# A change to a kernel

A Trainium2 kernel in Tile. Each change is traced through the code before it is run; then its result is given, and at the end why.

## The inputs

From the reference program:

~~~python
D_MODEL = 1024
BATCH = 1
SEQ = 512
DEPTH = 1
DEC_BATCH = 8
DEC_SEQ = 16
PAST_LEN = 256
CHUNK = 64
SB_HEADS = 6
SB_DIM = 64
SB_WIDTH = SB_HEADS * SB_DIM
SB_BLOCK = 128
POOL_WINDOWS = (2, 4, 8, 16)
POOL_GROUPS = 4
POOL_GDIM = 64
POOL_WIDTH = POOL_GROUPS * POOL_GDIM
POOL_HIST = max(POOL_WINDOWS) - 1
GLA_HEADS = 4
GLA_DK = 96
GLA_DV = 96
GLA_KW = GLA_HEADS * GLA_DK
GLA_VW = GLA_HEADS * GLA_DV
GLA_RANK = 16
GLA_TAU = 16.0
N_BRANCH = 3
MEM_LEN = 256
X_HEADS = 4
X_DIM = D_MODEL // X_HEADS
FF = -(-8 * D_MODEL // (3 * 256)) * 256
EPS = 1e-6
IN_SPLITS = (SB_WIDTH, SB_WIDTH, SB_WIDTH, POOL_WIDTH, GLA_KW, GLA_KW, GLA_VW, GLA_VW, GLA_RANK, D_MODEL, D_MODEL, D_MODEL)
IN_WIDTH = 3 * SB_WIDTH + POOL_WIDTH + 2 * GLA_KW + 2 * GLA_VW + GLA_RANK + N_BRANCH * D_MODEL
kernel_name = 'stickbreak_pool_gla_hybrid_stream_step'
~~~

The reference program's inputs, by name, type and shape:

~~~text
x_prompt: float32 [1, 512, 1024]
x_sample: float32 [8, 16, 1024]
mem_prompt: float32 [1, 256, 1024]
cache_sb_k: float32 [1, 8, 256, 6, 64]
cache_sb_v: float32 [1, 8, 256, 6, 64]
state_pool: float32 [1, 8, 15, 256]
state_gla: float32 [1, 8, 4, 96, 96]
cache_mem_k: float32 [1, 8, 256, 4, 256]
cache_mem_v: float32 [1, 8, 256, 4, 256]
w_in: float32 [1, 1024, 6032]
w_gla_a2: float32 [1, 16, 384]
b_gla_a: float32 [1, 384]
gla_norm: float32 [1, 384]
w_pool: float32 [1, 4, 64, 64]
pool_scale: float32 [1, 256]
w_branch_a: float32 [1, 384, 1024]
w_branch_b: float32 [1, 256, 1024]
w_branch_c: float32 [1, 384, 1024]
w_mix_out: float32 [1, 1024, 1024]
mem_norm: float32 [1, 1024]
w_xq: float32 [1, 1024, 1024]
w_xk: float32 [1, 1024, 1024]
w_xv: float32 [1, 1024, 1024]
w_xo: float32 [1, 1024, 1024]
w_ffn_in: float32 [1, 1024, 5632]
w_ffn_out: float32 [1, 2816, 1024]
norm_mix_pre: float32 [1, 1024]
norm_mix_post: float32 [1, 1024]
norm_x_pre: float32 [1, 1024]
norm_x_post: float32 [1, 1024]
norm_ffn_pre: float32 [1, 1024]
norm_ffn_post: float32 [1, 1024]
~~~

## The kernel

This version passes the check below. Parts that the changes do not touch are left out, as marked.

~~~python
from contextlib import ExitStack
import concourse.bass as bass
import concourse.tile as tile
from concourse import bass_utils, mybir
from concourse.masks import make_identity
from concourse._compat import with_exitstack
F32 = mybir.dt.float32
F32R = mybir.dt.float32r
BF16 = mybir.dt.bfloat16
U32 = mybir.dt.uint32
AF = mybir.ActivationFunctionType
ALU = mybir.AluOpType
AX = mybir.AxisListType
P = 128
D = 1024
KT = 8
NT = 5
TOK = 640
HALF = 320
PARTS = ((0, 384), (384, 256))
NB = 8
EPS = 1e-6
SBW = 384
GW = 384
FF = 2816
# ... lines 26 to 37 left out
):
# ... lines 39 to 49 left out
    va = sbp.tile([P, NT, SBW], F32, name="va")
    p0 = open_pool("p0", "right")
    nc.scalar.preload_act_table_set("natural_log_exp_and_others")
    def bank(shape, tag="z", name="ps"):
        bufs = {"g": 2, "t": 2, "z": 2, "o": 2}[tag]
        return psum.tile(shape, F32, tag=tag, bufs=bufs, name=name)
# ... lines 56 to 80 left out
    def load_w8(w2d, cols, name, eng=None):
        return [load_w(w2d, 0, 4, cols, name + "a", eng), load_w(w2d, 4, 4, cols, name + "b", eng)]
    def load_w512(w2d, c0, cw, name):
        return [load_w(w2d, 2 * j, 2, [(c0, cw)], f"{name}{j}") for j in range(4)]
    def products(ps, todo, late, mid=None):
# ... lines 86 to 94 left out
    def gemm_nat(ps, xh, xl, t0, slots, c0, cw, late=None, mid=None):
        todo = []
        for wh, wl, k0, nk in slots:
            for kk in range(nk):
                k = k0 + kk
                ah, al = xh[:, k, t0:t0 + P], xl[:, k, t0:t0 + P]
                bh, bl = wh[:, kk, c0:c0 + cw], wl[:, kk, c0:c0 + cw]
                todo.append(((ah, bh), (ah, bl), (al, bh)))
        products(ps, todo, late, mid)
    def gemm_T(ps, slots, c0, xh, xl, t0, n, late=None):
# ... lines 105 to 112 left out
    def split(h, l, src):
        nc.scalar.copy(h, src)
        nc.vector.tensor_tensor(l, src, h.bitcast(F32), ALU.subtract)
# ... lines 116 to 132 left out
        nc.scalar.activation(junk, src, AF.Square, accum_out=ss)
        return rstd_of(ss, 1, D)
    def gain_tile(pool, g, tag, bufs=1):
# ... lines 136 to 148 left out
        for b, tp in enumerate(tps):
            split(dst_h[:, 4 * b:4 * b + 4, t0:t0 + P], dst_l[:, 4 * b:4 * b + 4, t0:t0 + P], tp)
    def normed(wpool, src, gain, bufs=2, xn=None):
# ... lines 152 to 163 left out
    def norm_T(wpool, src, gain, dst_h, dst_l, t0, bufs=2):
# ... lines 165 to 167 left out
    ident = const.tile([P, P], F32, name="ident")
# ... lines 169 to 178 left out
    hT_h = hpool.tile([P, KT, TOK], F32R, tag="th", name="hT_h")
    hT_l = hpool.tile([P, KT, TOK], F32R, tag="tl", name="hT_l")
    w_in2 = w_in[0]
    widths = [276] * 5 + [278] * 2
    def load_nat(c, raw=False):
        p0_, p1_ = sum(widths[:c]), sum(widths[:c + 1])
        cols, o = [], 0
        for w0_, wn in ((768, 384), (1408, 768), (2944, 16), (2176, 768)):
            lo, hi = max(o, p0_), min(o + wn, p1_)
            if lo < hi:
                cols.append((w0_ + lo - o, hi - lo))
# ... lines 190 to 192 left out
        return load_w8(w_in2, cols, f"n{c}")
    xts = [p0.tile([P, D], F32, tag="xt", bufs=3, name="xt") for i in range(NT)]
# ... lines 195 to 199 left out
    for i in range(2, NT):
# ... lines 201 to 205 left out
    for i in range(NT):
        xn = p0.tile([P, D], F32, tag="xn", bufs=3, name="xn")
# ... lines 208 to 233 left out
    seg = tmpc.tile([P, NB, 16], F32, name="seg")
    nc.gpsimd.memset(seg, 1.0)
    sel(seg, [[-16, NB], [0, 16]], 0, 1)
    sel(seg, [[16, NB], [0, 16]], 15, -1)
# ... lines 238 to 244 left out
    bmask = const.tile([P, NB], F32, name="bmask")
    nc.vector.tensor_copy(bmask, seg[:, :, 0])
    tmpc.release()
    gmask = const.tile([P, 2, NB], F32, name="gmask")
    nc.gpsimd.memset(gmask, 1.0)
    sel(gmask, [[128, 2], [-32, NB]], 0, 1)
    sel(gmask, [[-128, 2], [32, NB]], 31, -1)
# ... lines 252 to 271 left out
    qk_nat = natc.tile([P, NT, 2 * GW], F32, name="qk_nat")
    vg_nat = natc.tile([P, NT, 2 * GW], F32, name="vg_nat")
    lr_nat = natc.tile([P, NT, 16], F32, name="lr_nat")
    oa_h = oab.tile([P, 3, TOK], F32R, name="oa_h")
    oa_l = oab.tile([P, 3, TOK], F32R, name="oa_l")
# ... lines 277 to 285 left out
    for g, w in enumerate((2, 4, 8, 16)):
        f, r = g // 2, (g % 2) * 64
        nc.gpsimd.memset(rc[r:r + 64, f, :], 1.0 / w)
        for p_ in range(w - 1):
            nc.gpsimd.memset(rc[r:r + 64, f, p_:p_ + 1], 1.0 / (p_ + 1))
    w_in2 = w_in[0]
    regions = ((0, 384, va), (384, 1152, qk_nat), (1152, 1168, lr_nat), (1168, 1936, vg_nat))
    def nat_unit(c, ws, i, late=None):
        p0_, p1_ = sum(widths[:c]), sum(widths[:c + 1])
        ps = bank([P, p1_ - p0_], "g", "ps_n")
        gemm_nat(ps, hT_h, hT_l, i * P, ws, 0, p1_ - p0_, late)
        for r0, r1, dst in regions:
            lo, hi = max(r0, p0_), min(r1, p1_)
            if lo < hi:
                nc.scalar.copy(dst[:, i, lo - r0:hi - r0], ps[:, lo - p0_:hi - p0_])
    def proj_nat(c):
        ws = load_nat(c)
        for i in range(NT):
            nat_unit(c, ws, i)
    for c, i in ((0, 0), (0, 1), (1, 0), (1, 1), (0, 2), (1, 2), (0, 3), (1, 3), (0, 4), (1, 4)):
        nat_unit(c, (w_n0, w_n1)[c], i, 1 if i < 2 else None)
    U_p = poolw.tile([P, 2, 527], F32, name="U_p")
    U_s = poolw.tile([P, 2, NB, 31], F32, name="U_s")
    usc = poolw.tile([P, 2, P], F32, name="usc")
    nc.gpsimd.memset(U_p[:, :, 0:15], 0.0)
    hist = poolw.tile([NB * 15, 256], F32, name="hist")
    nc.sync.dma_start(hist, state_pool[0].rearrange("b j c -> (b j) c"))
    for f in range(2):
        tp = bank([P, P], "t", "tp_h")
        nc.tensor.transpose(tp[:, 0:120], hist[:, f * P:(f + 1) * P], ident[:120, :120])
        nc.vector.tensor_copy(U_s[:, f, :, 0:15], tp[:, 0:120].rearrange("p (b j) -> p b j", j=15))
    ws = load_w8(w_in2, [(1152, 256)], "u")
    for f in range(2):
        for half in range(2):
            ps = bank([P, HALF], "g", "ps_u")
            gemm_T(ps, ws, f * P, hT_h, hT_l, half * HALF, HALF)
            if half == 0:
                nc.scalar.copy(U_p[:, f, 15:335], ps)
            else:
                nc.scalar.copy(U_p[:, f, 335:527], ps[:, 0:192])
                nc.scalar.copy(usc[:, f, :], ps[:, 192:320])
# ... lines 327 to 329 left out
    A_s = poolw.tile([P, 2, NB, 31], F32, name="A_s")
    B_s = poolw.tile([P, 2, NB, 31], F32, name="B_s")
# ... lines 332 to 363 left out
    for t_i in range(2):
        un = poolw.tile([P, 256], F32, tag="un", bufs=2, name="un")
        tp = bank([P, 256], "t", "tp_u")
        for f in range(2):
            src = U_p[:, f, 399:527] if t_i == 0 else usc[:, f, :]
            nc.tensor.transpose(tp[:, f * P:(f + 1) * P], src, ident)
# ... lines 370 to 372 left out
        else:
            for b in range(NB):
                nc.sync.dma_start(pool_s[0, b], un[16 * b + 1:16 * b + 16, :])
    for c in range(3):
        ws = load_w8(w_in2, [(c * 256, 256)], f"qk{c}")
        for f in range(2):
            ft = 2 * c + f
            for half in range(2):
                ps = bank([P, HALF], "g", "ps_qk")
                gemm_T(ps, ws, f * P, hT_h, hT_l, half * HALF, HALF)
                dst = qkT[:, ft, half * HALF:(half + 1) * HALF]
                if ft < 3:
                    nc.scalar.mul(dst, ps, 0.125)
                else:
                    nc.any.tensor_copy(dst, ps)
    for i in range(NT):
        tp = bank([P, SBW], "t", "tp_k")
        for p_ in range(3):
            nc.tensor.transpose(tp[:, p_ * P:(p_ + 1) * P], qkT[:, 3 + p_, i * P:(i + 1) * P], ident)
        kst = poolw.tile([P, SBW], F32, tag="kst", bufs=2, name="kst")
        nc.any.tensor_copy(kst, tp)
        if i < 4:
            nc.sync.dma_start(sbk_p[0, 0, i * P:(i + 1) * P].rearrange("t h d -> t (h d)"), kst)
            nc.sync.dma_start(sbv_p[0, 0, i * P:(i + 1) * P].rearrange("t h d -> t (h d)"), va[:, i, :])
        else:
            nc.sync.dma_start(sbk_s[0].rearrange("b t h d -> (b t) (h d)"), kst)
            nc.sync.dma_start(sbv_s[0].rearrange("b t h d -> (b t) (h d)"), va[:, i, :])
    poolw.release()
    sbw = open_pool("sbw", "right")
    def softplus(z, n):
        t = sbw.tile([P, 512], F32, tag="t", bufs=3, name="sp")[:, 0:n]
# ... lines 404 to 408 left out
    def stick(z, t, m, n):
        w = sbw.tile([P, 512], F32, tag="w", bufs=3, name="w")[:, 0:m * n]
# ... lines 411 to 416 left out
    wTs, oacc = {}, {}
# ... lines 418 to 423 left out
    class PromptUnit:
        def __init__(self, i, ev, od):
            self.i, self.n, self.hs = i, (i + 1) * P, (ev, od)
        def scores(self):
            i, n = self.i, self.n
            m = len(self.hs[0])
            zs = [bank([P, 512], "z", "z")[:, 0:m * n] for _ in range(2)]
            for j in range(m):
                for r in range(2):
                    p_, rs = self.hs[r][j] // 2, slice(64 * r, 64 * r + 64)
                    nc.tensor.matmul(zs[r][:, j * n:(j + 1) * n], qkT[rs, p_, i * P:(i + 1) * P],
                                     qkT[rs, 3 + p_, 0:n], start=True, stop=True)
            self.w = []
            for z in zs:
# ... lines 438 to 440 left out
                mask_diag(w, i, m, n)
                self.w.append(w)
        def turn(self):
            for r, w in enumerate(self.w):
                hs = self.hs[r]
                tp = bank([P, 512], "t", "tp_w")
                for k in range(len(hs) * (self.i + 1)):
                    nc.tensor.transpose(tp[:, k * P:(k + 1) * P], w[:, k * P:(k + 1) * P], ident)
                wT = sbw.tile([P, 512], F32, tag="wT", bufs=2, name="wT")
                if r:
                    nc.scalar.copy(wT[:, 0:len(hs) * self.n], tp[:, 0:len(hs) * self.n])
                else:
                    nc.vector.tensor_copy(wT[:, 0:len(hs) * self.n], tp[:, 0:len(hs) * self.n])
                for j, h in enumerate(hs):
# ... lines 455 to 480 stand in the diff
            for half in range(2):
                tp = bank([P, 2, 2, P], "t", "tp_kc")
                for j in range(2):
                    for t_ in range(2):
                        nc.tensor.transpose(tp[:, j, t_, :], self.kn[:, 2 * half + j, t_, :], ident)
                if half:
                    nc.scalar.copy(kt[:, 2:4, 0:256], tp.rearrange("p j t k -> p j (t k)"))
                else:
                    nc.vector.tensor_copy(kt[:, 0:2, 0:256], tp.rearrange("p j t k -> p j (t k)"))
            nc.gpsimd.tensor_copy(kt[:, :, 256:272],
                                  qkT[:, 3 + p_, 512 + 64 * g:576 + 64 * g].rearrange("p (j q) -> p j q", q=16))
            self.bdq = bdq = sbw.tile([P, 4, 32], F32, tag="bdq", bufs=2, name="bdq")
            nc.gpsimd.memset(bdq, 0.0)
            for r in range(2):
                rs = slice(64 * r, 64 * r + 64)
# ... lines 496 to 502 stand in the diff
            t = softplus(z, 272)
            nc.vector.tensor_tensor(t[:, 256:272], t[:, 256:272], smask, ALU.mult)
            self.w = w = stick(z, t, 1, 272)
            nc.vector.copy_predicated(w[:, 256:272], invm.bitcast(U32), zero16)
            self.we = we = sbw.tile([P, NB, 16], F32, tag="we", bufs=2, name="we")
            nc.vector.tensor_tensor(we, w[:, None, 256:272].broadcast_to([P, NB, 16]),
                                    gmask[:, self.g, :, None].broadcast_to([P, NB, 16]), ALU.mult)
        def turn(self):
            tp = bank([P, 3, P], "t", "tp_ws")
            for k in range(2):
                nc.tensor.transpose(tp[:, k, :], self.w[:, k * P:(k + 1) * P], ident)
            nc.tensor.transpose(tp[:, 2, :], self.we.rearrange("p b k -> p (b k)"), ident)
            self.wT = sbw.tile([P, 3, P], F32, tag="wT", bufs=2, name="wTs")
            nc.vector.tensor_copy(self.wT, tp)
        def out(self):
            po = bank([P, P], "g", "pos")
            nc.tensor.matmul(po, self.wT[:, 2, :], va[:, 4, self.p_ * P:(self.p_ + 1) * P], start=True, stop=False)
            for k in range(2):
                for j in range(4):
                    js = slice(32 * j, 32 * j + 32)
                    nc.tensor.matmul(po[js, :], self.wT[:, k, js], self.vn[:, j, k, :], start=False, stop=(k == 1))
            self.on = sbw.tile([P, P], F32, tag="on", bufs=1, name="on")
            nc.scalar.copy(self.on, po)
        def back(self):
            po = bank([P, P], "g", "tp_on")
            nc.tensor.transpose(po, self.on, ident)
            pv = po.rearrange("p (j r q) -> p j r q", r=2, q=16)
            for r in range(2):
                rs = slice(64 * r, 64 * r + 64)
                cs = slice(512 + 64 * self.g, 576 + 64 * self.g)
                split(oa_h[rs, self.p_, cs].rearrange("p (j q) -> p j q", q=16),
                      oa_l[rs, self.p_, cs].rearrange("p (j q) -> p j q", q=16), pv[rs, :, r, :])
    invm = const.tile([P, 16], F32, name="invm")
    nc.vector.tensor_scalar(invm, smask, -1.0, 1.0, ALU.mult, ALU.add)
    zero16 = const.tile([P, 16], F32, name="zero16")
    nc.gpsimd.memset(zero16, 0.0)
# ... lines 539 to 561 stand in the diff
                    ws[c] = load_nat(c)
# ... lines 563 to 575 stand in the diff
    mrg = mrgp.tile([P, KT, TOK], F32, name="mrg")
    brp = open_pool("brp", "right")
    glw = open_pool("glw", "right")
    S = None
    def gla_prep(i):
        sample = i == 4
        qT = glw.tile([96, 4, P], F32, tag="qT", bufs=2, name="qT")
        kT = glw.tile([96, 4, P], F32, tag="kT", bufs=2, name="kT")
        tp = bank([96, 4, P], "t", "tp_q")
        for h in range(4):
            nc.tensor.transpose(tp[:, h, :], qk_nat[:, i, h * 96:(h + 1) * 96], ident)
        nc.scalar.mul(qT, tp, 96 ** -0.5)
        tp = bank([96, 4, P], "t", "tp_k")
        for h in range(4):
            nc.tensor.transpose(tp[:, h, :], qk_nat[:, i, GW + h * 96:GW + (h + 1) * 96], ident)
        nc.scalar.copy(kT, tp)
        tp = bank([16, P], "t", "tp_lr")
        nc.tensor.transpose(tp, lr_nat[:, i, :], ident)
        lrT = glw.tile([17, P], F32, tag="lrT", name="lrT")
        nc.gpsimd.memset(lrT, 1.0)
        nc.scalar.copy(lrT[0:16, :], tp)
# ... lines 597 to 608 left out
        nc.scalar.copy(bT, pb)
        E = glw.tile([96, 4, P], F32, tag="E", bufs=2, name="E")
# ... lines 611 to 616 left out
        eL = glw.tile([96, 4, NB], F32, tag="eL", bufs=2, name="eL")
# ... lines 618 to 621 left out
        nc.vector.tensor_tensor(E, E, qT, ALU.mult)
        return qT, kT, bT, E, eL
    def gla_main(i, pre, S):
        sample = i == 4
        levels = (8, 4, 2, 1) if sample else (64, 32, 16, 8, 4, 2, 1)
        qT, kT, bT, E, eL = pre
# ... lines 628 to 632 left out
        for h in range(4):
            nc.tensor.matmul(pa[:, h, :], kT[:, h, :], qT[:, h, :], start=True, stop=True)
        nc.vector.tensor_tensor(attT, pa, ident[:, None, :].broadcast_to([P, 4, P]), ALU.mult)
        for hh in levels:
            nb = 64 // hh
            nk = P - hh
            X = glw.tile([96, 4, P], F32, tag="X", bufs=2, name="X")
            def vw(t):
                return t.rearrange("p h (n two c) -> p (h n) two c", two=2, c=hh)
            bv, xv, kv, qv = vw(bT), vw(X), vw(kT), vw(qT)
            ref = bv[:, :, 0, hh - 1:hh].broadcast_to([96, 4 * nb, hh])
            if hh == 1:
                nc.vector.tensor_tensor(xv[:, :, 1, :], bv[:, :, 1, :], ref, ALU.subtract)
                nc.scalar.activation(xv[:, :, 1, :], xv[:, :, 1, :], AF.Exp, scale=1.0 / TAU)
                nc.gpsimd.tensor_copy(xv[:, :, 0, :], kv[:, :, 0, :])
            else:
                nc.vector.tensor_tensor(xv[:, :, 0, :], ref, bv[:, :, 0, :], ALU.subtract)
                nc.vector.tensor_tensor(xv[:, :, 1, :], bv[:, :, 1, :], ref, ALU.subtract)
                nc.scalar.activation(X, X, AF.Exp, scale=1.0 / TAU)
                nc.vector.tensor_tensor(xv[:, :, 0, :], xv[:, :, 0, :], kv[:, :, 0, :], ALU.mult)
            nc.vector.tensor_tensor(xv[:, :, 1, :], xv[:, :, 1, :], qv[:, :, 1, :], ALU.mult)
# ... lines 654 to 660 left out
        po = bank([P, 4, 96], "o", "po_g")
        if sample:
            for h in range(4):
                hs = slice(h * 96, (h + 1) * 96)
                nc.tensor.matmul(po[:, h, :], attT[:, h, :], v[:, hs], start=True, stop=False)
                qp = glw.tile([96, NB, 32], F32, tag="X", bufs=2, name="qp")
# ... lines 667 to 671 left out
                for q in range(2):
                    bs = slice(4 * q, 4 * q + 4)
                    st = glw.tile([96, 4, 96], F32, tag="st", bufs=1, name="st")
                    nc.sync.dma_start(st, state_gla[0, bs, h].rearrange("b k v -> k b v"))
                    for b in range(4 * q, 4 * q + 4):
                        j = b // 2
                        nc.tensor.matmul(po[32 * j:32 * j + 32, h, :], qp[:, b, :], st[:, b - 4 * q, :],
                                         start=False, stop=(b % 2 == 1))
                    ve = glw.tile([P, 4, 96], F32, tag="X", bufs=2, name="ve")
                    nc.vector.tensor_tensor(ve, v[:, None, hs].broadcast_to([P, 4, 96]),
                                            bmask[:, bs, None].broadcast_to([P, 4, 96]), ALU.mult)
                    pk = bank([96, 4, 96], "o", "pk")
                    nc.tensor.matmul(pk, kd[:, hs], ve, start=True, stop=True)
                    for b in range(4):
                        nc.vector.scalar_tensor_tensor(st[:, b, :], st[:, b, :], eL[:, h, 4 * q + b:4 * q + b + 1],
                                                       pk[:, b, :], ALU.mult, ALU.add)
                    nc.sync.dma_start(gla_s[0, bs, h].rearrange("b k v -> k b v"), st)
            S_new = None
        else:
            for h in range(4):
                hs = slice(h * 96, (h + 1) * 96)
                nc.tensor.matmul(po[:, h, :], attT[:, h, :], v[:, hs], start=True, stop=(S is None))
                if S is not None:
                    nc.tensor.matmul(po[:, h, :], E[:, h, :], S[:, h, :], start=False, stop=True)
            pk = bank([96, 4, 96], "o", "pk")
            for h in range(4):
                hs = slice(h * 96, (h + 1) * 96)
                nc.tensor.matmul(pk[:, h, :], kd[:, hs], v[:, hs], start=True, stop=True)
# ... lines 700 to 707 left out
                nc.sync.dma_start(gla_p[0, 0].rearrange("h k v -> k h v"), S_new)
        nc.scalar.activation(sg, gc, AF.Exp, scale=-1.0)
        nc.vector.tensor_scalar(sg, sg, 2.0 ** 63, None, ALU.min)
        nc.scalar.activation(sg, sg, AF.Ln, bias=1.0)
        nc.scalar.activation(sg, sg, AF.Exp, scale=-1.0)
        nc.vector.tensor_tensor(sg, sg, gc, ALU.mult)
        nc.vector.tensor_tensor(sg, sg, gn, ALU.mult)
        sq = glw.tile([P, GW], F32, tag="la", name="sq")
        nc.scalar.activation(sq, po, AF.Square)
        ss = stat.tile([P, 4], F32, tag="ss4", name="ss4")
        nc.vector.tensor_reduce(ss, sq.rearrange("p (h d) -> p h d", h=4), AX.X, ALU.add)
        r = rstd_of(ss, 4, 96)
        nc.vector.tensor_tensor(gc.rearrange("p (h d) -> p h d", h=4), po,
                                r[:, :, None].broadcast_to([P, 4, 96]), ALU.mult)
        nc.vector.tensor_tensor(gc, gc, sg, ALU.mult)
# ... lines 723 to 730 stand in the diff
            gla_main(i, pre, None)
        else:
            S = gla_main(i, pre, S)
        pre = nxt
    glw.release()
    def branch(g0, w_b, kx, oh, ol, pool, name, mode, mh=None, ml=None):
        for c in range(4):
            wg = load_w8(w_in2, [(g0 + c * 256, 256)], f"g{name}{c}")
            wb = [load_w(w_b, 0, kx, [(c * 256, 256)], f"b{name}{c}")]
            for f in range(2):
                ft = 2 * c + f
                for half in range(2):
                    sl = slice(half * HALF, (half + 1) * HALF)
                    ps = bank([P, HALF], "g", "ps_g")
# ... lines 745 to 758 left out
                    if mode == "last":
                        split(mh[:, ft, sl], ml[:, ft, sl], m)
    branch(2960, w_branch_a[0], 3, oa_h, oa_l, brp, "a", "first")
# ... lines 762 to 765 left out
    for i in range(NT):
        tp = bank([P, 3, P], "t", "tp_oc")
        for p_ in range(3):
            nc.tensor.transpose(tp[:, p_, :], vg_nat[:, i, GW + p_ * P:GW + (p_ + 1) * P], ident)
        split(oc_h[:, :, i * P:(i + 1) * P], oc_l[:, :, i * P:(i + 1) * P], tp)
# ... lines 771 to 773 left out
    mT_h = mpool.tile([P, KT, TOK], F32R, name="mT_h")
    mT_l = mpool.tile([P, KT, TOK], F32R, name="mT_l")
# ... lines 776 to 780 left out
    X = resid.tile([P, NT, D], F32, name="X")
    ypool = open_pool("ypool", "right")
    Y = ypool.tile([P, NT, D], F32, name="Y")
    for i in range(NT):
        nc.sync.dma_start(X[:, i, :], x_rows(i))
    class ProjD:
        def __init__(self, w2d, xh, xl, Y, wpool, gain, name):
            self.w2d, self.xh, self.xl, self.Y, self.wpool, self.gain, self.name = w2d, xh, xl, Y, wpool, gain, name
            self.ssp = stat.tile([P, NT, 2], F32, tag="ssp", bufs=2, name="ssp")
            self.ws = load_w512(w2d, 0, 512, name + "0")
        def unit(self, i, c, mid=None):
            ps = bank([P, 512], "g", "ps_d")
            gemm_nat(ps, self.xh, self.xl, i * P, self.ws, 0, 512, None, mid)
            junk = self.wpool.tile([P, 512], F32, tag="junk", bufs=1, name="junk")
            nc.scalar.activation(junk, ps, AF.Square, accum_out=self.ssp[:, i, c:c + 1])
            cs = slice(c * 512, (c + 1) * 512)
            nc.vector.tensor_tensor(self.Y[:, i, cs], ps, self.gain[:, cs], ALU.mult)
        def start(self, i):
            self.unit(i, 0)
        def finish(self, wpool, gain2, done, order=tuple(range(NT)), in_y=False):
            self.ws = load_w512(self.w2d, 512, 512, self.name + "1")
            res = self.Y if in_y else X
            xns = {}
            for j, i in enumerate(order):
                self.unit(i, 1, (lambda: done(order[j - 2], xns[order[j - 2]])) if j > 1 else None)
                ss = stat.tile([P, 1], F32, tag="ss", name="ss")
                nc.vector.tensor_reduce(ss, self.ssp[:, i, :], AX.X, ALU.add)
                r = rstd_of(ss, 1, D)
                for cs in (slice(0, 512), slice(512, D)):
# ... lines 810 to 816 left out
    xT_h = hpool.tile([P, KT, TOK], F32R, tag="th", name="xT_h")
    xT_l = hpool.tile([P, KT, TOK], F32R, tag="tl", name="xT_l")
# ... lines 819 to 821 left out
    for i in range(NT):
# ... lines 823 to 826 left out
    qT = xap.tile([P, KT, 656], F32, name="qT")
    mkT = xap.tile([P, KT, 256], F32, name="mkT")
    mv = xap.tile([P, 2, D], F32, name="mv")
    nc.gpsimd.memset(qT[:, :, 640:656], 0.0)
    def proj_q():
        chunks = {}
        def load(c):
            chunks[c] = load_w8(w_xq[0], [(c * 256, 256)], f"xq{c}")
        def unit(c, f, part):
            t0, n = PARTS[part]
            ps = bank([P, n], "g", "ps_xq")
            gemm_T(ps, chunks[c], f * P, xT_h, xT_l, t0, n, 1 if c < 2 else None)
            nc.scalar.mul(qT[:, 2 * c + f, t0:t0 + n], ps, 1.0 / 16.0)
        for c in range(2):
            load(c)
        for part in range(2):
            for c in range(2):
                for f in range(2):
                    unit(c, f, part)
# ... lines 846 to 850 left out
        for c in range(2, 4):
            load(c)
            if c == 3:
                mem = mem_norm_T()
            for f in range(2):
                for part in range(2):
                    unit(c, f, part)
        return mem
    def mem_norm_T():
        mkp = open_pool("mkp", "right")
        memT_h = mkp.tile([P, KT, 256], F32R, name="memT_h")
        memT_l = mkp.tile([P, KT, 256], F32R, name="memT_l")
        mw = open_pool("mw", "right")
        gm = gain_tile(mw, mem_norm, "gm")
        for i in range(2):
            xt = mw.tile([P, D], F32, tag="xt", bufs=1, name="mt")
            nc.sync.dma_start(xt, mem_prompt[0, i * P:(i + 1) * P, :])
            norm_T(mw, xt, gm, memT_h, memT_l, i * P)
        mw.release()
        return mkp, memT_h, memT_l
    xw = open_pool("xw")
    mkp, memT_h, memT_l = proj_q()
    xsw = open_pool("xsw", "right")
    oT_h = hpool.tile([P, KT, TOK], F32R, tag="th", name="oT_h")
    oT_l = hpool.tile([P, KT, TOK], F32R, tag="tl", name="oT_l")
    def softmax(ps, n):
        mx = stat.tile([P, n], F32, tag=f"mx{n}", name="mx")
        nc.vector.tensor_reduce(mx, ps, AX.X, ALU.max)
        nc.vector.tensor_scalar(mx, mx, -1.0, None, ALU.mult)
        pr = xw.tile([P, 2, 256], F32, tag="pr", bufs=2, name="pr")
        sm = stat.tile([P, n], F32, tag=f"sm{n}", name="sm")
        for j in range(n):
            nc.scalar.activation(pr[:, j, :], ps[:, j, :], AF.Exp, bias=mx[:, j:j + 1],
                                 accum_out=sm[:, j:j + 1])
        nc.vector.reciprocal(sm, sm)
# ... lines 886 to 957 stand in the diff
            for dk in range(2):
                k = 4 * hp + 2 * j + dk
                nc.tensor.matmul(ps[:, j, :], qT[:, k, i * P:(i + 1) * P], mkT[:, k, :],
                                 start=(dk == 0), stop=(dk == 1))
        return softmax(ps, 2)
    def xp_out(i, hp, pr):
        tp = bank([P, 2, 2, P], "t", "tp_p")
        for j in range(2):
            for m in range(2):
                nc.tensor.transpose(tp[:, j, m, :], pr[:, j, m * P:(m + 1) * P], ident)
        pT = xw.tile([P, 2, 2, P], F32, tag="pT", bufs=2, name="pT")
        nc.any.tensor_copy(pT, tp)
        po = bank([P, 4, P], "o", "xo")
        for j in range(2):
            for dk in range(2):
                for m in range(2):
                    c0 = (2 * hp + j) * 256 + dk * P
# ... lines 975 to 991 stand in the diff
    Y = ypool.tile([P, NT, D], F32, name="Y2")
    nw = open_pool("nw2", "right")
    g1 = gain_tile(nw, norm_x_post, "g1")
    g2 = gain_tile(nw, norm_ffn_pre, "g2")
    xo = ProjD(w_xo[0], oT_h, oT_l, Y, nw, g1, "xo")
    pend = None
    ready = [4]
    for u in range(8):
        pr = xp_score(u // 2, u % 2)
        if u % 2 and ready:
            xo.start(ready.pop())
        if pend:
            xp_out(*pend)
            if pend[1]:
                ready.append(pend[0])
        pend = (u // 2, u % 2, pr)
    xp_out(*pend)
# ... lines 1009 to 1014 left out
    fT_h = fpool.tile([P, KT, TOK], F32R, name="fT_h")
    fT_l = fpool.tile([P, KT, TOK], F32R, name="fT_l")
    xd = tc.dram_tile([NT, P, D], F32, name="xd")
# ... lines 1018 to 1024 left out
    def after_xo(i, xn):
        for b, tp in enumerate(transposed(xn)):
            ks = slice(4 * b, 4 * b + 4)
            nc.scalar.copy(x32(i)[:, ks, :], tp)
            src = tp.rearrange("p k (two c) -> p k two c", two=2) if i == 4 else tp
            split(cols(fT_h[:, ks], i), cols(fT_l[:, ks], i), src)
# ... lines 1031 to 1035 left out
    Y = X
# ... lines 1037 to 1044 left out
    def s_prep(a, b, o):
# ... lines 1046 to 1050 left out
        split(S_h[:, 0:8, o:o + w], S_l[:, 0:8, o:o + w], b)
        split(S_h[:, 8:16, o:o + w], S_l[:, 8:16, o:o + w], a)
    def gt(k):
        return [(t[:, k, 0:512], t[:, k, 512:TOK]) for t in (ga_h, ga_l)]
    def g_split(k, s):
        (ph_, sh_), (pl_, sl_) = gt(k)
        two = lambda t: t.rearrange("p (t c) -> p t c", t=2)
        split(two(ph_), two(pl_), s[:, :, 64:H2])
        split(two(sh_), two(sl_), s[:, :, 0:64])
# ... lines 1060 to 1063 left out
    class Unit:
        def __init__(self, n, k):
            self.n, self.k, self.w = n, k, {}
        def load(self):
            wv = w1.rearrange("(k p) c -> p k c", p=P)
            c0 = self.n * P
            self.ra = ring.tile([P, 2, 4, P], F32, tag="raw", bufs=3, name="ra")
            self.rb = ring.tile([P, 2, 4, P], F32, tag="raw", bufs=3, name="rb")
            for j in range(2):
                nc.sync.dma_start(self.ra[:, j], wv[:, 0:4, c0 + j * FF:c0 + j * FF + P])
            for j in range(2):
                nc.sync.dma_start(self.rb[:, j], wv[:, 4:8, c0 + (1 - j) * FF:c0 + (1 - j) * FF + P])
# ... lines 1076 to 1083 left out
        def parts(self, which):
            src, names = {"ra": (self.ra, ("P1", "P6")), "ta": (self.ta, ("P5", "P7")),
                          "rb": (self.rb, ("P3", "P2")), "t4": (self.t4, ("P4",))}[which]
            pool, tags, bufs = (fpool, ("t4h", "t4l"), 1) if which == "t4" else (ring, ("wh", "wl"), 4)
            h = pool.tile(list(src.shape), F32R, tag=tags[0], bufs=bufs, name="wh_f")
            l = pool.tile(list(src.shape), F32R, tag=tags[1], bufs=bufs, name="wl_f")
            split(h, l, src)
            for j, nm in enumerate(names):
                self.w[nm] = (h[:, j], l[:, j])
        def mm(self, nm, ps, start, stop=True):
# ... lines 1094 to 1101 left out
        def p1(self):
# ... lines 1103 to 1105 left out
            nc.scalar.copy(self.p1s, self.X)
        def p6(self):
            self.mm("P6", self.X, False)
            self.u2 = fpool.tile([P, H2], F32, tag="u2", bufs=1, name="u2")
            nc.scalar.copy(self.u2, self.X)
# ... lines 1111 to 1117 left out
        def p5(self):
# ... lines 1119 to 1121 left out
            nc.scalar.copy(self.p5s, self.Zb)
# ... lines 1123 to 1133 left out
    def plain_units(mids):
        ws = [load_w8(w1, [(k * P, P), (FF + k * P, P)], f"f{k}") for k in range(2)]
        st = [fpool.tile([P, 2, H2], F32, tag="sc"[k], bufs=1, name="s") for k in range(2)]
        for part, (t0, w) in enumerate(PARTS):
            sl = slice(t0, t0 + w)
            for k in range(2):
                s = st[k].rearrange("p t c -> p (t c)")
                pg = bank([P, w], "gz"[k], "pg")
                gemm_T(pg, ws[k], 0, fT_h, fT_l, t0, w, 1)
                with tc.issue_after(xo.exp.ins):
                    nc.scalar.activation(s[:, sl], pg, AF.Silu)
                pu = bank([P, w], "go"[k], "pu")
                gemm_T(pu, ws[k], P, fT_h, fT_l, t0, w, 1)
                nc.vector.tensor_tensor(s[:, sl], pu, s[:, sl], ALU.mult)
                if part == 0:
                    mids[k]()
                else:
                    g_split(k, st[k])
    def w2_load(n):
        return load_raw(w2, n, 1, [(0, D)], f"o{n}")
# ... lines 1154 to 1163 left out
    ssp = stat.tile([P, NT, 3], F32, tag="sspf", bufs=1, name="sspf")
    units, n = [], 0
    for ph, nk in enumerate(PHASES):
        units.append([Unit(n + k, k) for k in range(nk)])
        n += nk
    flat = [u for ph in units for u in ph]
# ... lines 1170 to 1172 left out
    for ph, nk in enumerate(PHASES):
        us = units[ph]
        if ph == 0:
            plain_units(s_mid)
            us = us[2:]
            us[0].load()
# ... lines 1179 to 1181 left out
        with tc.manual_schedule(engines={mybir.EngineType.PE}):
            for j, u in enumerate(us):
                nx_ = us[j + 1] if j + 1 < len(us) else None
                if nx_:
                    nx_.load()
# ... lines 1187 to 1224 left out
        n0 = units[ph][0].n
        wo = [w2_parts(w2_load(n0 + k)) for k in range(nk)]
        nxt = units[ph + 1][0] if not last_ph else None
        if last_ph:
            Xr = hpool.tile([P, NT, D], F32, tag="th", name="Xr")
            for i in range(NT):
                nc.sync.dma_start(Xr[:, i, :], xd[i])
        else:
            nxt.load()
        def finish(i, part, n):
            c0, w, ps = part
            cs = slice(c0, c0 + w)
            dst = Y[:, i, cs]
            if ph == 0:
                nc.scalar.copy(dst, ps)
                return
            if not last_ph:
                nc.vector.tensor_tensor(dst, ps, dst, addop)
                return
            y = fw.tile([P, 512], F32, tag="y", bufs=2, name="y")[:, 0:w]
            nc.vector.tensor_tensor(y, ps, dst, addop)
            nc.vector.tensor_tensor(dst, y, g_post[:, cs], ALU.mult)
            junk = fw.tile([P, 512], F32, tag="junk", bufs=1, name="junk")
            nc.scalar.activation(junk[:, 0:w], y, AF.Square, accum_out=ssp[:, i, n:n + 1])
        with tc.manual_schedule(engines={mybir.EngineType.PE}):
            acc = [(0, 512, bank([P, 512], "zzoog"[i], "acc")) for i in range(NT)]
            early = nk - 2
            for k in range(early):
                for i in range(NT):
                    out_mms(i, k, wo[k], 0, 512, acc[i][2], k == 0, False)
            if not last_ph:
                for i in range(NT):
# ... lines 1257 to 1259 left out
                acc = [(512, 512, bank([P, 512], "zzoog"[i], "acc")) for i in range(NT)]
                for k in range(nk):
                    for i in range(NT):
# ... lines 1263 to 1265 left out
                nxt.sums()
# ... lines 1267 to 1308 left out
def kernel(**inputs):
# ... lines 1310 to 1316 left out
    for name in _INS:
        a = _np.ascontiguousarray(inputs[name])
        arrays[f"in_{name}_dram"] = a
        args.append(nc.dram_tensor(f"in_{name}_dram", a.shape, _mybir.dt.from_np(a.dtype), kind="ExternalInput").ap())
    for i, (shape, dtype) in enumerate(_OUTS):
        dt = _mybir.dt.from_np(_np.dtype(dtype))
        args.append(nc.dram_tensor(f"out_{i}_dram", shape, dt, kind="ExternalOutput").ap())
# ... lines 1324 to 1327 left out
~~~

## The check

Each version is built for the chip and then run in the instruction-level simulator with its race detector on. The run must end, and the outputs must be finite and agree with the reference within bounds. A version can fail by a data race, a semaphore race, a deadlock, NaN or inf, wrong values, a read of memory that it has not written, or a refusal by the build. The simulator fills memory that was never written with NaN and refuses most reads of bytes that still belong to an earlier tile. Tile gives a tile its slot at its first write; tiles of one tag take their slots in the order in which the code first writes them, while other ready work may be reordered; a deadlock over slots is found when the kernel is built.

## Change 1, to the kernel above

~~~diff
--- before.py
+++ after.py
@@ -455,26 +455,27 @@
                     wTs[self.i, h] = wT[:, j * self.n:(j + 1) * self.n]
         def out(self):
             i = self.i
-            if self.hs[0][0] == 0:
-                oacc[i] = bank([P, 3, P], "o", "po")
             for h in self.hs[0]:
                 p_ = h // 2
                 for k in range(i + 1):
                     for r in range(2):
-                        nc.tensor.matmul(oacc[i][64 * r:64 * r + 64, p_, :], va[:, k, (h + r) * 64:(h + r + 1) * 64],
+                        nc.tensor.matmul(po_acc[64 * r:64 * r + 64, p_, :], va[:, k, (h + r) * 64:(h + r + 1) * 64],
                                          wTs[i, h + r][:, k * P:(k + 1) * P], start=(k == 0), stop=(k == i))
             if self.hs[1][-1] == 5:
-                split(oa_h[:, :, i * P:(i + 1) * P], oa_l[:, :, i * P:(i + 1) * P], oacc[i])
+                split(oa_h[:, :, i * P:(i + 1) * P], oa_l[:, :, i * P:(i + 1) * P], po_acc)
     class SampleUnit:
         def __init__(self, p_, g):
             self.p_, self.g = p_, g
-        def load(self):
-            self.kn = sbw.tile([P, 4, 2, P], F32, tag="kn", bufs=1, name="kn")
-            self.vn = sbw.tile([P, 4, 2, P], F32, tag="vn", bufs=1, name="vn")
-            for src, dst in ((cache_sb_k, self.kn), (cache_sb_v, self.vn)):
-                for j in range(4):
-                    nc.sync.dma_start(dst[:, j], src[0, 4 * self.g + j, :, 2 * self.p_:2 * self.p_ + 2, :]
-                                      .rearrange("(t p) h d -> p t (h d)", p=P))
+        def load(self, v):
+            t = sbw.tile([P, 4, 2, P], F32, tag=("kn", "vn")[v], bufs=1, name=("kn", "vn")[v])
+            src = (cache_sb_k, cache_sb_v)[v]
+            for j in range(4):
+                nc.sync.dma_start(t[:, j], src[0, 4 * self.g + j, :, 2 * self.p_:2 * self.p_ + 2, :]
+                                  .rearrange("(t p) h d -> p t (h d)", p=P))
+            if v:
+                self.vn = t
+            else:
+                self.kn = t
         def keys(self):
             p_, g = self.p_, self.g
             self.kt = kt = sbw.tile([P, 4, 272], F32, tag="kt", bufs=1, name="kt")
@@ -496,7 +497,7 @@
                 nc.gpsimd.tensor_copy(bdq[rs, :, 16 * r:16 * r + 16],
                                       qkT[rs, p_, 512 + 64 * g:576 + 64 * g].rearrange("p (j q) -> p j q", q=16))
         def scores(self):
-            z = bank([P, 272], "z", "zs")
+            z = zs_acc
             for j in range(4):
                 nc.tensor.matmul(z[32 * j:32 * j + 32, :], self.bdq[:, j, :], self.kt[:, j, :],
                                  start=True, stop=True)
@@ -539,23 +540,31 @@
     pu = [PromptUnit(i, (h,), (h + 1,)) for i in (3, 2) for h in (0, 2, 4)]
     pu += [PromptUnit(1, (0, 2), (1, 3)), PromptUnit(1, (4,), (5,)), PromptUnit(0, (0, 2, 4), (1, 3, 5))]
     su = [SampleUnit(p_, g) for p_ in range(3) for g in range(2)]
-    units = []
-    for j in range(len(pu)):
-        units.append(pu[j])
-        if j < len(su):
-            units.append(su[j])
-    fill = [(c, i) for c in range(2, 5) for i in range(NT)]
+    units = pu[0:2]
+    for j in range(len(su)):
+        units += [su[j]] + pu[j + 2:j + 3]
+    units += pu[len(su) + 2:]
+    po_acc = bank([P, 3, P], "o", "po")
+    zs_acc = bank([P, 272], "o", "zs")
+    fill = [(c, i) for c in range(2, 6) for i in range(NT)][:17]
     ws = {}
-    su[0].load()
+    su[0].load(0)
+    su[0].load(1)
+    lag = 3
     with tc.manual_schedule(engines={mybir.EngineType.PE}):
-        su[0].keys()
         units[0].scores()
-        for j in range(1, len(units) + 2):
-            old = units[j - 2] if 2 <= j else None
+        for j in range(1, len(units) + lag):
+            old = units[j - lag] if lag <= j else None
+            nxt = units[j + 1] if j + 1 < len(units) else None
+            if isinstance(nxt, SampleUnit):
+                nxt.keys()
+                k = su.index(nxt) + 1
+                if k < len(su):
+                    su[k].load(0)
             if old:
                 old.turn()
-            if 3 <= j and isinstance(units[j - 3], SampleUnit):
-                units[j - 3].back()
+            if lag < j and isinstance(units[j - lag - 1], SampleUnit):
+                units[j - lag - 1].back()
             if fill:
                 c, i = fill.pop(0)
                 if i == 0:
@@ -563,13 +572,12 @@
                 nat_unit(c, ws[c], i)
             if old:
                 old.out()
+                if isinstance(old, SampleUnit):
+                    k = su.index(old) + 1
+                    if k < len(su):
+                        su[k].load(1)
             if j < len(units):
                 units[j].scores()
-                if isinstance(units[j], SampleUnit):
-                    k = su.index(units[j]) + 1
-                    if k < len(su):
-                        su[k].load()
-                        su[k].keys()
     sbw.release()
     sbp.release()
     mrgp = open_pool("mrgp", "right")
@@ -723,8 +731,9 @@
         return S_new
     order = (0, 1, 4, 2, 3)
     pre = gla_prep(0)
-    for c in range(5, 7):
-        proj_nat(c)
+    for i in range(2, NT):
+        nat_unit(5, ws[5], i)
+    proj_nat(6)
     for j, i in enumerate(order):
         nxt = gla_prep(order[j + 1]) if j + 1 < NT else None
         if i == 4:
@@ -886,72 +895,91 @@
         for j in range(n):
             nc.vector.tensor_scalar(pr[:, j, :], pr[:, j, :], sm[:, j:j + 1], None, ALU.mult)
         return pr
-    def xs_load(b):
-        kT = xsw.tile([P, KT, 256], F32, tag="kTs", bufs=1, name="kTs")
-        kc = [xsw.tile([P, D], F32, tag="kc", bufs=2, name="kc") for _ in range(2)]
-        vc = [xsw.tile([P, D], F32, tag="vc", bufs=2, name="vc") for _ in range(2)]
-        for src, dst in ((cache_mem_k, kc), (cache_mem_v, vc)):
-            for i in range(2):
-                nc.sync.dma_start(dst[i], src[0, b, i * P:(i + 1) * P].rearrange("p h d -> p (h d)"))
-        for i in range(2):
+    PE = mybir.EngineType.PE
+    class Sample:
+        def __init__(self, b):
+            self.b, self.t0, self.kc, self.vc = b, 512 + 16 * b, [], []
+        def load(self, v, i):
+            t = xsw.tile([P, D], F32, tag=("kc", "vc")[v], bufs=2, name=("kc", "vc")[v])
+            src = (cache_mem_k, cache_mem_v)[v]
+            nc.sync.dma_start(t, src[0, self.b, i * P:(i + 1) * P].rearrange("p h d -> p (h d)"))
+            (self.kc, self.vc)[v].append(t)
+        def keys(self, i):
+            if i == 0:
+                self.kT = xsw.tile([P, KT, 256], F32, tag="kTs", bufs=1, name="kTs")
             for c in range(2):
                 tp = bank([P, 4, P], "t", "tp_ck")
                 for f in range(4):
-                    nc.tensor.transpose(tp[:, f, :], kc[i][:, (4 * c + f) * P:(4 * c + f + 1) * P], ident)
-                nc.any.tensor_copy(kT[:, 4 * c:4 * c + 4, i * P:(i + 1) * P], tp)
-        return kT, vc
-    def xs_score(b, st):
-        kT, vc = st
-        ps = bank([P, 1, 256], "z", "xss")
-        t0 = 512 + 16 * b
-        for dk in range(2):
-            for h in range(4):
-                nc.tensor.matmul(ps[32 * h:32 * h + 32, 0, :], qT[:, 2 * h + dk, t0:t0 + 32], kT[:, 2 * h + dk, :],
-                                 start=(dk == 0), stop=(dk == 1))
-        return softmax(ps, 1), vc
-    def xs_out(b, st):
-        pr, vc = st
-        t0 = 512 + 16 * b
-        tp = bank([P, 2, P], "t", "tp_sp")
-        for m in range(2):
-            nc.tensor.transpose(tp[:, m, :], pr[:, 0, m * P:(m + 1) * P], ident)
-        pT = xsw.tile([P, 2, P], F32, tag="pTs", bufs=1, name="pTs")
-        nc.any.tensor_copy(pT, tp)
-        po = bank([P, 256], "o", "xso")
-        for m in range(2):
-            for h in range(4):
-                nc.tensor.matmul(po[32 * h:32 * h + 32, :], pT[:, m, 32 * h:32 * h + 32],
-                                 vc[m][:, h * 256:(h + 1) * 256], start=(m == 0), stop=(m == 1))
-        on = xsw.tile([P, 256], F32, tag="on", bufs=1, name="on")
-        nc.any.tensor_copy(on, po)
-        tp = bank([P, 2, P], "t", "tp_so")
-        for dk in range(2):
-            nc.tensor.transpose(tp[:, dk, :], on[:, dk * P:(dk + 1) * P], ident)
-        src = tp.rearrange("p dk (h q) -> p dk h q", q=32)[:, :, :, 0:16]
-        def dst(t):
-            return t[:, :, t0:t0 + 16].rearrange("p (h dk) q -> p dk h q", dk=2)
-        split(dst(oT_h), dst(oT_l), src)
-    def mem_k(c):
-        ws = load_w8(w_xk[0], [(c * 256, 256)], f"xk{c}")
-        mkn = mkp.tile([P, 2, 256], F32, tag="mkn", bufs=1, name="mkn")
-        for i in range(2):
+                    nc.tensor.transpose(tp[:, f, :], self.kc[i][:, (4 * c + f) * P:(4 * c + f + 1) * P], ident)
+                dst = self.kT[:, 4 * c:4 * c + 4, i * P:(i + 1) * P]
+                if c:
+                    nc.vector.tensor_copy(dst, tp)
+                else:
+                    nc.scalar.copy(dst, tp)
+        def score(self):
+            ps = bank([P, 1, 256], "z", "xss")
+            for dk in range(2):
+                for h in range(4):
+                    nc.tensor.matmul(ps[32 * h:32 * h + 32, 0, :], qT[:, 2 * h + dk, self.t0:self.t0 + 32],
+                                     self.kT[:, 2 * h + dk, :], start=(dk == 0), stop=(dk == 1))
+            self.pr = softmax(ps, 1)
+        def weights(self):
+            tp = bank([P, 2, P], "z", "tp_sp")
+            for m in range(2):
+                nc.tensor.transpose(tp[:, m, :], self.pr[:, 0, m * P:(m + 1) * P], ident)
+            self.pT = xsw.tile([P, 2, P], F32, tag="pTs", bufs=1, name="pTs")
+            nc.vector.tensor_copy(self.pT, tp)
+        def out(self):
+            po = bank([P, 256], "o", "xso")
+            for m in range(2):
+                for h in range(4):
+                    nc.tensor.matmul(po[32 * h:32 * h + 32, :], self.pT[:, m, 32 * h:32 * h + 32],
+                                     self.vc[m][:, h * 256:(h + 1) * 256], start=(m == 0), stop=(m == 1))
+            self.on = xsw.tile([P, 256], F32, tag="on", bufs=1, name="on")
+            nc.scalar.copy(self.on, po)
+        def back(self):
+            tp = bank([P, 2, P], "o", "tp_so")
+            for dk in range(2):
+                nc.tensor.transpose(tp[:, dk, :], self.on[:, dk * P:(dk + 1) * P], ident)
+            src = tp.rearrange("p dk (h q) -> p dk h q", q=32)[:, :, :, 0:16]
+            def dst(t):
+                return t[:, :, self.t0:self.t0 + 16].rearrange("p (h dk) q -> p dk h q", dk=2)
+            split(dst(oT_h), dst(oT_l), src)
+    class MemK:
+        def __init__(self, c):
+            self.c = c
+        def unit(self, i):
+            c = self.c
+            if i == 0:
+                self.ws = load_w8(w_xk[0], [(c * 256, 256)], f"xk{c}")
+                self.mkn = mkp.tile([P, 2, 256], F32, tag="mkn", bufs=1, name="mkn")
             ps = bank([P, 256], "g", "ps_xk")
-            gemm_nat(ps, memT_h, memT_l, i * P, ws, 0, 256, 2 if c == 0 else None)
-            nc.scalar.copy(mkn[:, i, :], ps)
-        nc.sync.dma_start(memk_p[0, 0, :, c, :].rearrange("(i p) d -> p i d", p=P), mkn)
-        tp = bank([P, 2, 2, P], "t", "tp_mk")
-        for f in range(2):
-            for i in range(2):
-                nc.tensor.transpose(tp[:, f, i, :], mkn[:, i, f * P:(f + 1) * P], ident)
-        nc.any.tensor_copy(mkT[:, 2 * c:2 * c + 2, :], tp.rearrange("p f i m -> p f (i m)"))
-    def mem_v(c):
-        ws = load_w8(w_xv[0], [(c * 256, 256)], f"xv{c}")
-        for i in range(2):
+            gemm_nat(ps, memT_h, memT_l, i * P, self.ws, 0, 256, 2 if c == 0 else None)
+            nc.scalar.copy(self.mkn[:, i, :], ps)
+            if i:
+                nc.sync.dma_start(memk_p[0, 0, :, c, :].rearrange("(i p) d -> p i d", p=P), self.mkn)
+        def back(self):
+            c = self.c
+            tp = bank([P, 2, 2, P], "o", "tp_mk")
+            for f in range(2):
+                for i in range(2):
+                    nc.tensor.transpose(tp[:, f, i, :], self.mkn[:, i, f * P:(f + 1) * P], ident)
+            nc.vector.tensor_copy(mkT[:, 2 * c:2 * c + 2, :], tp.rearrange("p f i m -> p f (i m)"))
+    class MemV:
+        def __init__(self, c):
+            self.c = c
+        def unit(self, i):
+            c = self.c
+            if i == 0:
+                self.ws = load_w8(w_xv[0], [(c * 256, 256)], f"xv{c}")
             ps = bank([P, 256], "g", "ps_xv")
-            gemm_nat(ps, memT_h, memT_l, i * P, ws, 0, 256, 2 if c == 0 else None)
+            gemm_nat(ps, memT_h, memT_l, i * P, self.ws, 0, 256, 2 if c == 0 else None)
             nc.scalar.copy(mv[:, i, c * 256:(c + 1) * 256], ps)
-        nc.sync.dma_start(memv_p[0, 0, :, c, :].rearrange("(i p) d -> p i d", p=P),
-                          mv[:, :, c * 256:(c + 1) * 256])
+            if i:
+                nc.sync.dma_start(memv_p[0, 0, :, c, :].rearrange("(i p) d -> p i d", p=P),
+                                  mv[:, :, c * 256:(c + 1) * 256])
+        def back(self):
+            pass
     def xp_score(i, hp):
         ps = bank([P, 2, 256], "z", "xs")
         for j in range(2):
@@ -975,17 +1003,39 @@
                     nc.tensor.matmul(po[:, 2 * j + dk, :], mv[:, m, c0:c0 + P], pT[:, j, m, :],
                                      start=(m == 0), stop=(m == 1))
         split(oT_h[:, 4 * hp:4 * hp + 4, i * P:(i + 1) * P], oT_l[:, 4 * hp:4 * hp + 4, i * P:(i + 1) * P], po)
-    pend = None
-    ld = xs_load(0)
-    for u in range(NB):
-        sc = xs_score(u, ld)
+    sm = [Sample(b_) for b_ in range(NB)] + [None] * 2
+    mem = [MemK(c) for c in range(4)] + [MemV(c) for c in range(4)]
+    for v in range(2):
+        for i in range(2):
+            sm[0].load(v, i)
+    def keys(u, i):
+        if sm[u]:
+            sm[u].keys(i)
         if u + 1 < NB:
-            ld = xs_load(u + 1)
-        (mem_k if u < 4 else mem_v)(u % 4)
-        if pend:
-            xs_out(*pend)
-        pend = (u, sc)
-    xs_out(*pend)
+            sm[u + 1].load(0, i)
+    with tc.manual_schedule(engines={PE}):
+        keys(0, 0)
+        keys(0, 1)
+        for u in range(NB + 1):
+            if u < NB:
+                mem[u].unit(0)
+                keys(u + 1, 0)
+            if u:
+                mem[u - 1].back()
+            if u < NB:
+                sm[u].score()
+            if u:
+                sm[u - 1].out()
+                for i in range(2):
+                    if u < NB:
+                        sm[u].load(1, i)
+            if u < NB:
+                mem[u].unit(1)
+                keys(u + 1, 1)
+            if u:
+                sm[u - 1].back()
+            if u < NB:
+                sm[u].weights()
     xsw.release()
     mkp.release()
     ypool = open_pool("ypool2", "right")
~~~

### Trace

1. Hunks in order.
   - Prompt `out`: `oacc[i]` becomes one PSUM tile `po_acc` (tag "o"). `SampleUnit.load(v)` is split into kn and vn (bufs=1 each).
   - Sample `scores`: `z = zs_acc`, a second "o" tile.
   - Driver: new unit order, `lag = 3`, 17 fill items, moved `keys` and `load`.
   - GLA: `nat_unit(5, ws[5], i)` for i = 2..4, then `proj_nat(6)`.
   - Cross attention: `Sample`, `MemK`, `MemV` touch tags kTs, kc, vc, pTs, on, mkn and banks z, o, t, g.
   - Cross attention driver: a PE `manual_schedule` loop of NB + 1 trips, with `sm` padded by two None.

2. Unit order. `pu` has 9 entries and `su` has 6. The list is P0 P1 S2 P3 S4 P5 S6 P7 S8 P9 S10 P11 S12 P13 P14, so 15 units. `range(1, 18)` gives 17 trips, and `[:17]` gives 17 fills: chunks 2, 3, 4 whole and (5,0), (5,1). The last pops on trip 17. GLA then does rows 2..4 of chunk 5, so each row is written once. `ws[5]` is set at (5,0) and no printed line rebinds `ws` before its use. Chunk 5 covers columns 1380..1658, all in `vg_nat`, written before `gla_main`. The body of `load_w` is left out, but two chunks were already live together in the first loop over `(w_n0, w_n1)`.

3. Does any sample unit score before its keys? `keys()` runs on trip j when `units[j + 1]` is a sample: S2 at j=1, S4 at j=3, S12 at j=11. Scores come at j=2, 4, 12. The single kt slot is rewritten at j=3, after S2's scores at j=2 in PE order. kn is loaded with `su[k].load(0)` right after the previous keys have read it. vn of su1 is loaded after `old.out()` of su0 at j=5, and is needed at j=7. Every name has a writer first.

4. Are units drained? `old = units[j - 3]`, so j=3 turns P0 and j=17 turns P14. `back` takes `units[j - 4]`: S2 at j=6, S12 at j=16. `on` (bufs=1) is written by `out` at j=5, read by back at j=6, and written again at j=7. The closing trip reaches index 13, a prompt unit, and unit 14 is one too. No sample result is lost.

5. Is `po_acc` mixed between blocks i? Units 0, 1, 3 are i=3; then `self.hs[1][-1] == 5` splits it. Units 5, 7, 9 are i=2, units 11 and 13 are i=1, unit 14 is i=0. The blocks do not interleave. Sample `out` uses "g". The next block's first matmul writes after the split reads, an order Tile makes from the tile's access history. Each start=True clears the bits of the bank over its quadrants. Within one h the r=0 and r=1 groups sit in quadrants 0-1 and 2-3, and earlier h columns are finished, so only bits nobody needs are cleared. The tile is 384 fp32 columns, inside one bank.

6. `zs_acc` is 272 columns. Together with `po_acc` it fills both "o" slots; first writes are zs at j=2 and po at j=3. Nothing else in this loop asks for "o". GLA asks afterwards, when both have had their last access.

7. Tag "w" has 3 slots but lag 3 wants more. Is this a slot deadlock? A prompt unit takes 2, a sample takes 1. P0a, P0b, P1a fill the slots; P1b waits for P0's turn at j=3. Before that turn, PE has scores P1 (z banks freed by P0's w), scores S2 (`zs_acc`, not z) and keys S4 (t banks, kt free). None needs P1b. After the turn, P1b and S2 get slots, so scores P3 at j=3 gets its z banks. P3a and P3b need P1's turn at j=4, and scores P5 at j=5 follows it.
   - Middle: scores P7 needs P5's two w tiles, freed by P3's turn at j=6. Scores S8 needs S6's w, which takes the slot freed by S4's turn at j=7.
   - Last: scores P14 at j=14 needs P13's w tiles, which need P11's turn, placed before scores in trip 14. P14a then waits for S12's turn at j=15 and P14b for P13's at j=16; P14 turns at j=17.
   Had the sample kept a "z" bank, the start would be tighter; with `zs_acc` no cycle forms. Tag "t" tiles are freed by the same w writes, in order.

8. `we` and `bdq` have 2 slots. S4's `we` coexists with S2's only until j=5; S6 writes its own after j=6. `wT` has 2: turn and out share a trip, and the previous out precedes the turn.

9. Cross attention, kTs has bufs=1, yet `keys(u + 1, 0)` is called before `sm[u].score()`. Does PE wait on itself? PE's transposes for it go to two "t" banks; only the ACT and DVE copies need the kTs slot. PE then needs for `score` one z bank and the old kT, not a t bank: `back` and `tp_mk` moved to "o", `tp_sp` to "z". Score finishes, kT is released, the copies run, and `keys(u + 1, 1)` gets t banks. The copies wait for a slot while other ready work is scheduled, so the inversion is harmless.

10. mkn has the same inversion. `mem[u].unit(0)` for u=1 leaves its copy waiting in one g bank; `mem[0].back()` transposes the old mkn into "o", releasing it along with its output DMA. The second g bank is untouched until `unit(1)`, placed later. Closed by the position of `mem[u - 1].back()`.

11. Remaining slots. "o" takes at most tp_mk, xso, tp_so per trip; their readers write mkT, `on` (old reader is the prior back) and oT. "z" takes xss and tp_sp; tp_sp's copy needs pTs, freed by `out(u-1)` earlier in the trip. vc of `sm[u]` loads after `out(u-1)`. kc: `keys(0,0)` reads kc[0] before `sm[1].load(0,0)` reuses the slot.

12. Ends. u=7 calls `keys(8, i)`: `sm[8]` is None, and 9 < 8 is false. u=8 does `mem[7].back()` (pass), `out(7)` and `back(7)`. mkT of c=3 is written at u=4, mv of c=3 at u=7. All eight memory units and samples complete. `sm` inside `softmax` is local. The query slice ends at 624+32=656, the width of qT.

13. Operand rules. No GpSimd instruction was added on PSUM; new copies are ACT or DVE with fp32 to SBUF. Matmul outputs start at partitions 0/32/64/96. Tag shapes and counts are unchanged, so no pool grows.

14. Weighing. No certain fault is found. The riskiest new access is the write of the next kTs tile traced before the score that reads the old one; it is closed by PE not needing a t bank or that copy before `score`. The three-slot w tag under lag 3 is next, closed by turn standing before scores. The forecast is a pass, with slot deadlock as the main residual risk.

Verdict before the run: it passes the check (chance of passing: 82 in 100).

### Result

The version passed the check.

## Why change 1 passed

A near version read memory that it had not written, or went out of bounds:

~~~text
RuntimeError: Attempt to read data for sbuf tensor vg_nat_393 (id: 69) accessed memory that's partially uninitialized
~~~

From that version to this one:

~~~diff
--- before.py
+++ after.py
@@ -547,5 +547,5 @@
     po_acc = bank([P, 3, P], "o", "po")
     zs_acc = bank([P, 272], "o", "zs")
-    fill = [(c, i) for c in range(2, 6) for i in range(NT)][:18]
+    fill = [(c, i) for c in range(2, 6) for i in range(NT)][:17]
     ws = {}
     su[0].load(0)
@@ -732,5 +732,5 @@
     order = (0, 1, 4, 2, 3)
     pre = gla_prep(0)
-    for i in range(3, NT):
+    for i in range(2, NT):
         nat_unit(5, ws[5], i)
     proj_nat(6)
~~~

The easiest place to break is the hand-over of chunk 5 between the fill list and the GLA section. `units` has 15 entries and `lag = 3`, so `range(1, len(units) + lag)` runs 17 trips, and each pops at most one item. `[:17]` holds chunks 2, 3 and 4 (15 items) plus (5,0) and (5,1), so the list empties on the last trip. `for i in range(2, NT):` with `nat_unit(5, ws[5], i)` then writes rows 2, 3 and 4, before the `gla_main` loop.

The near version had `[:18]` and `range(3, NT)`. Its 18th item, (5,2), had no trip to pop it, and the later loop began at row 3. Row 2 of chunk 5, 278 columns that all fall in `vg_nat`, had no writer. That matches the message: a read of `vg_nat_393` "partially uninitialized". The missing write follows from the code; that an unwritten read is refused is the checker's rule. The reading instruction is not named; it is likely a GLA read of row 2.

The slot risks close as well. `old.turn()` stands before `units[j].scores()`, which releases "w" tiles in time, and the early kTs transposes need only "t" banks, which `score` does not use.

The trace in hindsight. The forecast was right. Step 2 decided it: 17 trips, 17 fills, and GLA rows 2 to 4, so "each row is written once". That is exactly the count on which the near version failed, although step 14 ranked the kTs order as the riskiest access instead. 

Step 2's remark on chunk 5's weights staying live rests partly on the left-out body of `load_w`. Step 7's account of when z banks and "t" tiles are released rests on left-out lines of `softplus`, `stick` and the prompt scores. The pass settles both doubts for the build and the simulator: no slot deadlock arose and `ws[5]` stayed usable. A chip run is not run.

To carry over. When work is popped one item per trip of a pipelined loop and the rest is done after it, count the trips, the list length and the first index of the later loop together, because an item beyond the last trip is dropped silently and its rows stay unwritten.
